# A change to a kernel

A Trainium2 kernel in Tile. Each change is traced through the code before it is run; then its result is given, and at the end why.

## The inputs

From the reference program:

~~~python
D_MODEL = 1024
BATCH = 1
SEQ = 256
DEPTH = 1
N_MEM = 256
EPS = 1e-6
FOX_HEADS = 8
FOX_HEAD_DIM = 64
FOX_WIDTH = FOX_HEADS * FOX_HEAD_DIM
Q_BLOCK = 128
GDN_HEADS = 4
GDN_HEAD_DIM = 128
GDN_WIDTH = GDN_HEADS * GDN_HEAD_DIM
CONV_WIDTH = 4
CHUNK = 64
MIX_WIDTH = FOX_WIDTH + GDN_WIDTH
IN_PROJ_SIZES = (FOX_WIDTH, FOX_WIDTH, FOX_WIDTH, FOX_HEADS,
                 GDN_WIDTH, GDN_WIDTH, GDN_WIDTH, GDN_WIDTH, GDN_HEADS, GDN_HEADS)
IN_PROJ_WIDTH = sum(IN_PROJ_SIZES)
SPLIT_POINTS = tuple(np.cumsum(IN_PROJ_SIZES)[:-1].tolist())
MEM_HEADS = 4
MEM_HEAD_DIM = D_MODEL // MEM_HEADS
D_FF = 2816
FFN_RESIDUAL_WEIGHT = 0.5
CONV_WIDTH_2 = D_MODEL
CONV_TAPS = 31
DIFF_HEADS = 8
DIFF_HEAD_DIM = 64
DIFF_V_DIM = 2 * DIFF_HEAD_DIM
QK_WIDTH = DIFF_HEADS * 2 * DIFF_HEAD_DIM
ATTN_WIDTH = DIFF_HEADS * DIFF_V_DIM
ROPE_THETA = 500000.0
ROPE_DIM = DIFF_HEAD_DIM // 4
IN_SIZES = (CONV_WIDTH_2, CONV_WIDTH_2, QK_WIDTH, QK_WIDTH, ATTN_WIDTH, D_MODEL, D_MODEL)
def setup_inputs(seed=0):
    out = dict(first_inputs(seed))
    for name, value in second_inputs(seed + 1).items():
        if name != "x":
            out[name + "_2"] = value
    return out
def setup_inputs(seed=0):
    import zlib
    import numpy as np
    out = dict(_drawn_inputs(seed))
    spreads = {}
    factors = {'ffn1_post_norm': 3.338,
     'gdn_out_norm': 3.304,
     'mix_post_norm': 2.901,
     'mem_pre_norm': 3.858,
     'mem_kv_norm': 2.733,
     'mem_post_norm': 3.343,
     'ffn2_pre_norm': 4.346,
     'ffn2_post_norm': 6.842,
     'norm1_g_2': 6.874,
     'conv_dw_b_2': 64.0,
     'conv_ln_g_2': 43.695,
     'conv_ln_b_2': 64.0,
     'b_pw2_2': 64.0,
     'q_norm_g_2': 8.0,
     'k_norm_g_2': 8.0,
     'lambda_q1_2': 64.0,
     'lambda_k1_2': 64.0,
     'lambda_q2_2': 8.0,
     'lambda_k2_2': 8.0,
     'subln_g_2': 39.775,
     'norm2_g_2': 6.784,
     'router_bias_2': 8.0}
    for name, (base, spread) in spreads.items():
        noise = np.random.default_rng([zlib.crc32(name.encode()), seed]).standard_normal(out[name].shape)
        drawn = base * np.exp(spread * noise) if base else spread * noise
        out[name] = __import__('jax').numpy.asarray(drawn.astype(out[name].dtype))
    for name, factor in factors.items():
        out[name] = (out[name] * factor).astype(out[name].dtype)
    return out
~~~

## The kernel

This version passes the check below. Parts that the changes do not touch are left out, as marked.

~~~python
import math
from contextlib import ExitStack
import concourse.bass as bass
from concourse import mybir
dt = mybir.dt
F32, F32R, I32 = dt.float32, dt.float32r, dt.int32
AF = mybir.ActivationFunctionType
ALU = mybir.AluOpType
AX = mybir.AxisListType
PSUM = bass.MemoryType.PSUM
P = 128
T = 256
D = 1024
EPS = 1e-6
DFF = 2816
NEG = -1e30
NL, NS = 14, 40
WX, LB = 0, 1
LAMBDA_INIT = 0.8 - 0.6 * math.exp(0.0)
TWO_PI = (6.28125, 0.0019350051879882812, 3.0199159819567533e-07)
COFF, CW = {}, 0
for _n, _w in (("ident", P), ("tri", P), ("triblk", P), ("blk1", P), ("gmask", P), ("lvl", 6 * P),
# ... lines 23 to 28 left out
    def put(name, v):
        o, w = COFF[name]
        c[: v.shape[0], o : o + w] = v
    r, q = np.arange(P)[:, None], np.arange(P)[None, :]
    tri = r <= q
    same = r // 64 == q // 64
# ... lines 35 to 49 left out
def _freqs():
    import numpy as np
    return np.power(500000.0, -np.arange(0, 16, 2) / 16.0).astype(np.float32)[None]
class Net:
    def __init__(self, tc, A, es):
        self.tc, self.nc, self.A, self.es = tc, tc.nc, A, es
        pool = lambda name, bufs, **k: es.enter_context(tc.tile_pool(name=name, bufs=bufs, **k))
# ... lines 57 to 61 left out
        self.ps = pool("ps", 8, space=PSUM)
        nc = self.nc
        self.ident = self.cst.tile([P, P], F32, name="ident")
        nc.sync.dma_start(self.ident, A["consts"][:, :P])
        self.mhalf = self.cst.tile([P, 64], F32, name="mhalf")
        nc.gpsimd.memset(self.mhalf, -0.5)
        self.ones = self.cst.tile([P, P], F32, name="ones")
        nc.gpsimd.memset(self.ones, 1.0)
        self.h = self.cst.tile([P, 2, D], F32, name="h")
    def c(self, name):
        o, w = COFF[name]
        return self.C[:, o - self.C0 : o - self.C0 + w]
    def load_consts(self, pool, first, last):
        self.C0 = COFF[first][0]
        n = sum(COFF[last]) - self.C0
        self.C = pool.tile([P, n], F32, name="C")
        self.nc.scalar.dma_start(self.C, self.A["consts"][:, self.C0 : self.C0 + n])
    def psum(self, name="ps"):
        return self.ps.tile([P, 512], F32, name=name, tag="ps")
    def rstd(self, ss, n, mean, out=None, mul=1.0):
        nc = self.nc
        w = ss.shape[-1]
        o = out if out is not None else self.act.tile([P, w], F32, name="rs", tag="rs", bufs=4)
        nc.gpsimd.tensor_scalar(o, ss, mean, EPS, ALU.mult, ALU.add)
        nc.gpsimd.tensor_tensor(o, o, self.mhalf[: o.shape[0], :w], ALU.pow)
        if mul != 1.0:
            nc.gpsimd.tensor_scalar(o, o, mul, None, ALU.mult)
        return o
    def bcast(self, vec, n=D, tag="gB", bufs=2, eng=None):
        t = self.act.tile([P, n], F32, name=tag, tag=tag, bufs=bufs)
        (eng or self.nc.sync).dma_start(t, vec.broadcast_to([P, n]))
        return t
    def split(self, hi, lo, src):
        self.nc.scalar.copy(hi, src)
        self.nc.vector.tensor_sub(lo, src, hi.bitcast(F32))
    def transpose_split(self, src, hi, lo, t):
        nc = self.nc
        n = src.shape[-1] // P
        pt = self.psum("tp")
        for c in range(n):
            nc.tensor.transpose(pt[:, c * P : (c + 1) * P], src[:, c * P : (c + 1) * P], self.ident)
        pv = pt[:, : n * P].rearrange("p (c t) -> p c t", c=n)
        sl = slice(t * P, (t + 1) * P)
        self.split(hi[:, :, sl], lo[:, :, sl], pv)
    def xT(self, tag="xT", bufs=1, kc=8):
        hi = self.act.tile([P, kc, T], F32R, name=tag + "h", tag=tag + "h", bufs=bufs)
        lo = self.act.tile([P, kc, T], F32R, name=tag + "l", tag=tag + "l", bufs=bufs)
        return hi, lo
    def norm_T(self, src, gain, tag="xT"):
        nc = self.nc
        gB = self.bcast(gain)
        ss = self.act.tile([P, 2, 2], F32, name="ss", tag="ss2", bufs=4)
        for t in range(2):
            for b in range(2):
                jk = self.act.tile([P, 512], F32, name="junk", tag="junk", bufs=1)
# ... lines 117 to 121 left out
        for t in range(2):
            for b in range(2):
                xn = self.act.tile([P, 512], F32, name="xn", tag="xn", bufs=3)
# ... lines 125 to 128 left out
    def post_norm(self, fps, gain, mul):
        nc = self.nc
        gB = self.bcast(gain)
        ss = self.act.tile([P, 2, 2], F32, name="ss2", tag="ss2", bufs=4)
        for t in range(2):
            for b in range(2):
                jk = self.act.tile([P, 512], F32, name="junk", tag="junk", bufs=1)
# ... lines 136 to 138 left out
            for b in range(2):
                s = slice(b * 512, b * 512 + 512)
                tmp = self.act.tile([P, 512], F32, name="xn", tag="xn", bufs=3)
                nc.vector.scalar_tensor_tensor(tmp, fps[t][b], rs, gB[:, s], ALU.mult, ALU.mult)
                nc.vector.tensor_add(self.h[:, t, s], self.h[:, t, s], tmp)
    def gran(self, ap):
        nc = self.nc
        kc, n = ap.shape[0] // P, ap.shape[1]
        raw = self.wraw.tile([P, kc, n], F32, name="wraw", tag="wraw")
        nc.sync.dma_start(raw, ap.rearrange("(c p) n -> p c n", p=P))
        return self.wsplit(raw)
    def wsplit(self, raw):
        kc, n = raw.shape[1:]
        out = []
        st = min(kc, max(1, 1024 // n))
        for c in range(0, kc, st):
            hi = self.whi.tile([P, st, n], F32R, name="whi", tag="whi")
            lo = self.wlo.tile([P, st, n], F32R, name="wlo", tag="wlo")
            self.split(hi, lo, raw[:, c : c + st])
            out += [(hi[:, i], lo[:, i]) for i in range(st)]
        return out
    def lin_tok(self, xT, W, c0, n, ps):
        nc = self.nc
        xh, xl = xT
        K = W.shape[0] // P
# ... lines 164 to 172 left out
    def lin_wide(self, xT, W, last=True):
        nc = self.nc
        xh, xl = xT
        K = W.shape[0] // P
        ps = [[self.psum("lw") for _ in range(2)] for _ in range(2)]
# ... lines 178 to 189 left out
    def load_x(self):
        x = self.A["x"][0].rearrange("(t p) d -> p t d", p=P)
        for t in range(2):
            self.nc.sync.dma_start(self.h[:, t], x[:, t])
    def ffn(self, n):
# ... lines 195 to 197 left out
        with self.tc.tile_pool(name="ffn", bufs=1) as pool:
            hh = pool.tile([P, DFF // P, T], F32R, name="hh")
            hl = pool.tile([P, DFF // P, T], F32R, name="hl")
            for c0 in range(0, DFF, 512):
# ... lines 202 to 207 left out
                for t in range(2):
                    s = pool.tile([P, 512], F32, name="s", tag="s", bufs=3)
# ... lines 210 to 214 left out
    def lin_feat(self, xT, W, c0, ps):
        nc = self.nc
        xh, xl = xT
        K = W.shape[0] // P
# ... lines 219 to 227 left out
    def cols(self, rows, n, name="cols"):
        nc = self.nc
        r = self.act.tile([n, P], F32, name="rowsT", tag="rowsT", bufs=2)
        nc.sync.dma_start(r, rows)
        pt = self.psum("tp")
        nc.tensor.transpose(pt[:, :n], r, self.ident[:n, :n])
        o = self.mp.tile([P, n], F32, name=name)
        nc.vector.tensor_copy(o, pt[:, :n])
        return o
    def w2(self, name):
        return self.mp.tile([P, 4, P], F32, name=name, tag="w2", bufs=20)
    def mixer(self):
        nc, A, tc = self.nc, self.A, self.tc
        W = A["w_in"][0]
        xT = self.norm_T(self.h, A["mix_pre_norm"])
        with tc.tile_pool(name="mix", bufs=1) as mp:
# ... lines 244 to 253 left out
    def gates(self, xT, W):
        nc, A, mp = self.nc, self.A, self.mp
        xh, xl = xT
        w = mp.tile([P, 8, 32], F32, name="wsm")
# ... lines 258 to 260 left out
        wh = mp.tile([P, 8, 32], F32R, name="wsmh")
        wl = mp.tile([P, 8, 32], F32R, name="wsml")
        self.split(wh, wl, w)
        ps = self.psum("gt")
# ... lines 265 to 268 left out
        gt = mp.tile([32, T], F32, name="gt")
# ... lines 270 to 273 left out
        bias = mp.tile([P, 16], F32, name="gbias")
# ... lines 275 to 277 left out
        alog = mp.tile([P, 4], F32, name="alog")
        nc.scalar.dma_start(alog, A["gdn_a_log"].broadcast_to([P, 4]))
        coef = mp.tile([P, 16], F32, name="gcoef")
# ... lines 281 to 283 left out
        sgn = mp.tile([P, 16], F32, name="gsgn")
# ... lines 285 to 287 left out
        mk = lambda n: mp.tile([P, 2, 16], F32, name=n)
# ... lines 289 to 291 left out
        beta = mp.tile([P, 2, 4], F32, name="beta")
# ... lines 293 to 314 left out
        nF = mp.tile([8, T], F32, name="nF")
# ... lines 316 to 322 left out
        Fq = mp.tile([P, 2, 8], F32, name="Fq")
        nc.vector.tensor_copy(Fq, pq[:, 0:16].rearrange("p (t h) -> p t h", t=2))
        gc = mp.tile([P, 2, 2, 4], F32, name="gc")
        nc.vector.tensor_copy(gc, pq[:, 16:32].rearrange("p (a t h) -> p a t h", a=2, t=2))
        gcum, glast = gc[:, 0], gc[:, 1]
        eg = mp.tile([P, 2, 4], F32, name="eg")
        nc.scalar.activation(eg, gcum, AF.Exp)
        etail = mp.tile([P, 2, 4], F32, name="etail")
# ... lines 331 to 333 left out
    def gdn_inputs(self, xT, W, g):
        nc, A, mp = self.nc, self.A, self.mp
# ... lines 336 to 338 left out
        for gi, nm in enumerate(("k", "q", "v")):
# ... lines 340 to 342 left out
            cv = mp.tile([P, 4, T], F32, name="cv", tag="cv", bufs=2)
# ... lines 344 to 351 left out
            for t in range(2):
# ... lines 353 to 362 left out
                jk = self.act.tile([P, 512], F32, name="junk", tag="junk", bufs=1)
                nc.scalar.activation(jk, pt, AF.Square)
                ss = self.act.tile([P, 4], F32, name="ss4", tag="ss4", bufs=4)
# ... lines 366 to 410 left out
    def gdn_decay(self, g, t, out):
        nc, mp = self.nc, self.mp
# ... lines 413 to 418 left out
        DT = self.w2("DT")
# ... lines 420 to 423 left out
        egl = mp.tile([P, 4, 2], F32, name="egl", tag="egl%d" % t)
        nc.scalar.activation(egl, pv[:, :, 63:P:64], AF.Exp)
        out["DT", t], out["egl", t] = DT, egl
    def gdn_inverse(self, t, out):
        nc, mp = self.nc, self.mp
# ... lines 429 to 433 left out
        M = self.w2("M")
        nc.vector.tensor_mul(M, v4(pk), out["DT", t])
        lvl = self.c("lvl")
        TT = self.w2("TT")
        T_ = self.w2("T_")
# ... lines 439 to 463 left out
    def fox_proj(self, xT, W):
        nc, mp = self.nc, self.mp
        qk = []
        for nm, c0, sc in (("q", 0, 0.125), ("k", 512, 1.0)):
            ps = [self.psum("fq") for _ in range(4)]
            self.lin_feat(xT, W, c0, ps)
            d = mp.tile([P, 4, T], F32, name="f" + nm)
# ... lines 471 to 474 left out
        ps = [self.psum("fv") for _ in range(2)]
        self.lin_tok(xT, W, 1024, 512, ps)
        v = mp.tile([P, 2, 512], F32, name="fvv")
# ... lines 478 to 480 left out
    def fox(self, qkv, g, mT):
        nc, mp = self.nc, self.mp
# ... lines 483 to 485 left out
        for hg in range(4):
            s = mp.tile([P, 2, 3 * P], F32, name="fs", tag="fs", bufs=2)
# ... lines 488 to 499 left out
            mx = mp.tile([P, 2, 2], F32, name="fmx", tag="fmx", bufs=2)
            sm = mp.tile([P, 2, 2], F32, name="fsm", tag="fsm", bufs=2)
# ... lines 502 to 508 left out
            for j in range(2):
# ... lines 510 to 518 left out
                pT = mp.tile([P, 3 * P], F32, name="fpT", tag="fpT", bufs=2)
# ... lines 520 to 526 left out
    def gdn(self, g, tk, mT):
        nc, A, mp = self.nc, self.A, self.mp
        v4 = lambda a: a.rearrange("p (h d) -> p h d", h=4)
        gnB = mp.tile([P, P], F32, name="gnB")
        nc.scalar.dma_start(gnB, A["gdn_out_norm"].broadcast_to([P, P]))
        S = None
        for t in range(2):
            TT = tk["TT", t]
# ... lines 535 to 543 left out
            for hf in range(2):
                n, b = 2 * t + hf, 64 * hf
                r = slice(b, b + 64)
                if S is None:
                    vn = u
                else:
# ... lines 550 to 554 left out
                for m in range(4):
                    o = po[r, m * P : (m + 1) * P]
                    if S is not None:
                        nc.tensor.matmul(o, tk["qdT", t][:, m, r], S[:, m], start=True, stop=False)
                    nc.tensor.matmul(o, tk["aT", t][r, m, r], vn[r, m], start=S is None, stop=True)
                if n == 3:
                    break
# ... lines 562 to 564 left out
                S2 = self.w2("S")
                if S is None:
                    nc.vector.tensor_copy(S2, v4(pS))
                else:
# ... lines 569 to 571 left out
                S = S2
            jk = self.act.tile([P, 512], F32, name="junk", tag="junk", bufs=1)
            nc.scalar.activation(jk, po, AF.Square)
            ss = self.act.tile([P, 4], F32, name="ss4", tag="ss4", bufs=4)
            nc.vector.tensor_reduce(ss, v4(jk), AX.X, ALU.add)
            rs = self.rstd(ss, P, 1.0 / P)
            y = self.w2("gy4")
# ... lines 579 to 583 left out
    def memory(self):
        nc, A, tc = self.nc, self.A, self.tc
        with tc.tile_pool(name="mem", bufs=1) as mp:
            m = mp.tile([P, 2, D], F32, name="m")
            nc.sync.dma_start(m, A["mem"][0].rearrange("(t p) d -> p t d", p=P))
            mT = self.norm_T(m, A["mem_kv_norm"])
            W = A["mem_w_kv"][0]
            kT = mp.tile([P, 8, T], F32, name="mkT")
            v = mp.tile([P, 2, D], F32, name="mv")
            qT = mp.tile([P, 8, T], F32, name="mqT")
            def feat(xT, W, dst, sc):
                for c0 in range(0, D, 512):
                    ps = [self.psum("mf") for _ in range(4)]
                    self.lin_feat(xT, W, c0, ps)
                    for j in range(4):
                        nc.scalar.activation(dst[:, c0 // P + j], ps[j][:, :T], AF.Copy, scale=sc)
# ... lines 600 to 608 left out
            for h in range(4):
# ... lines 610 to 614 left out
                p = mp.tile([P, 2, T], F32, name="mp", tag="mp", bufs=2)
                mx = mp.tile([P, 2], F32, name="mmx", tag="mmx", bufs=2)
                sm = mp.tile([P, 2], F32, name="msm", tag="msm", bufs=2)
                pv = ps.rearrange("p (t k) -> p t k", t=2)
                nc.vector.tensor_reduce(mx, pv, AX.X, ALU.max, negate=True)
                for t in range(2):
                    nc.scalar.activation(p[:, t], pv[:, t], AF.Exp, bias=mx[:, t : t + 1],
# ... lines 622 to 630 left out
                pT = mp.tile([P, 2, T], F32, name="mpT", tag="mpT", bufs=2)
                nc.scalar.copy(pT, pp.rearrange("p (k t) -> p k t", k=2))
                po = self.psum("mo")
                for j in range(2):
                    for k in range(2):
                        c = 2 * h + j
                        nc.tensor.matmul(po[:, j * T : (j + 1) * T], v[:, k, c * P : (c + 1) * P], pT[:, k],
                                         start=k == 0, stop=k == 1)
                self.split(oT[0][:, 2 * h : 2 * h + 2], oT[1][:, 2 * h : 2 * h + 2],
                           po.rearrange("p (j t) -> p j t", j=2))
            f = self.lin_wide(oT, A["mem_w_o"][0])
            self.post_norm(f, A["mem_post_norm"], 1.0)
    def ada(self):
        nc, A, tc = self.nc, self.A, self.tc
        self.modc = self.cst.tile([P, 48], F32, name="modc")
        dr = self.es.enter_context(tc.tile_pool(name="dram", bufs=1, space=bass.MemoryType.DRAM))
        raw = dr.tile([1, 6 * D], F32, name="modraw")
        self.modr = dr.tile([48, P], F32, name="modr")
        with tc.tile_pool(name="ada", bufs=1) as mp:
# ... lines 650 to 652 left out
            for g in range(3):
                ps = self.psum("ada")
                for k in range(0, 8):
                    w = self.wraw.tile([P, 2048], F32, name="wraw", tag="wraw")
# ... lines 657 to 660 left out
                for j in range(4):
                    row = mp.tile([1, 512], F32, name="adar", tag="adar", bufs=2)
                    nc.vector.tensor_copy(row, ps[32 * j : 32 * j + 1, :])
                    nc.scalar.dma_start(raw[:, g * 2048 + j * 512 : g * 2048 + (j + 1) * 512], row)
            r = mp.tile([48, P], F32, name="modrow")
            b = mp.tile([48, P], F32, name="brow")
# ... lines 667 to 672 left out
            nc.vector.tensor_copy(self.modc, pt[:, :48])
    def mod_row(self, i, **k):
        return self.bcast(self.modr[8 * i : 8 * i + 8, :].rearrange("c p -> (c p)").unsqueeze(0), **k)
    def norm_mod_T(self, gain, i):
        nc, A = self.nc, self.A
        g = self.act.tile([8, P], F32, name="rowsT", tag="rowsT", bufs=2)
# ... lines 679 to 681 left out
        sc = self.act.tile([P, 8], F32, name="modsc", tag="modsc", bufs=2)
# ... lines 683 to 685 left out
        ss = self.act.tile([P, 2, 2], F32, name="ss", tag="ss2", bufs=4)
        for t in range(2):
            for b in range(2):
                jk = self.act.tile([P, 512], F32, name="junk", tag="junk", bufs=1)
# ... lines 690 to 694 left out
        for t in range(2):
            for b in range(2):
                xn = self.act.tile([P, 512], F32, name="xn", tag="xn", bufs=3)
                nc.vector.tensor_scalar(xn, self.h[:, t, b * 512 : b * 512 + 512], rs[:, t : t + 1], None, ALU.mult)
                pt = self.psum("tp")
                for c in range(4):
                    nc.tensor.transpose(pt[:, c * P : (c + 1) * P], xn[:, c * P : (c + 1) * P], self.ident)
                v = self.act.tile([P, 4, P], F32, name="xn", tag="xn", bufs=3)
                for c in range(4):
                    k = 4 * b + c
                    nc.vector.tensor_scalar(v[:, c], pt[:, c * P : (c + 1) * P], sc[:, k : k + 1], sh[:, k : k + 1],
                                            ALU.mult, ALU.add)
                sl = slice(t * P, (t + 1) * P)
                self.split(hi[:, 4 * b : 4 * b + 4, sl], lo[:, 4 * b : 4 * b + 4, sl], v)
        return hi, lo
    def block(self):
        nc, A, tc = self.nc, self.A, self.tc
        W = A["w_in_2"][0]
        with tc.tile_pool(name="blk", bufs=1) as mp:
# ... lines 714 to 718 left out
            for n, c0 in (("sgc", 5120), ("sga", 6144)):
                s = mp.tile([P, 2, D], F32, name=n)
# ... lines 721 to 731 left out
            for t in range(2):
                for b in range(2):
                    s = slice(b * 512, b * 512 + 512)
                    v = self.act.tile([P, 512], F32, name="xn", tag="xn", bufs=3)
                    nc.vector.tensor_add(v, f[t][b], bB[:, s])
# ... lines 737 to 739 left out
            f = self.lin_wide(mT, A["w_out_2"][0])
            gB = self.mod_row(2)
            self.add_gated(f, gB)
    def add_gated(self, f, gB):
        nc = self.nc
        for t in range(2):
            for b in range(2):
                s = slice(b * 512, b * 512 + 512)
                v = self.act.tile([P, 512], F32, name="xn", tag="xn", bufs=3)
                nc.vector.tensor_mul(v, f[t][b], gB[:, s])
                nc.vector.tensor_add(self.h[:, t, s], self.h[:, t, s], v)
    def conv_in(self, xT, W):
        nc, A, mp = self.nc, self.A, self.mp
# ... lines 753 to 755 left out
        y = mp.tile([P, 8, T], F32, name="cy")
        for b in range(2):
            pb = [self.psum("cb") for _ in range(4)]
            self.lin_feat(xT, W, 1024 + 512 * b, pb)
            u = mp.tile([P, 4, T], F32, name="cu", tag="cu", bufs=2)
# ... lines 761 to 767 left out
                def wcol(i):
                    r = i * 8 + c
                    return w[r // 128][:, r % 128 : r % 128 + 1]
# ... lines 771 to 776 left out
    def conv_norm(self, y):
        nc, A, mp = self.nc, self.A, self.mp
# ... lines 779 to 783 left out
        mu = mp.tile([P, T], F32, name="mu")
# ... lines 785 to 787 left out
        for c in range(8):
            sq = mp.tile([P, T], F32, name="csq", tag="csq", bufs=2)
            nc.scalar.activation(sq, y[:, c], AF.Square)
            nc.tensor.matmul(pv[:, :T], self.ones, sq, start=c == 0, stop=c == 7)
        v, s, q = (mp.tile([P, T], F32, name="cln%d" % i) for i in range(3))
# ... lines 793 to 803 left out
        for c in (0, 4):
            self.split(hi[:, c : c + 4], lo[:, c : c + 4], y[:, c : c + 4])
        return hi, lo
    def rope_tables(self):
        nc, A, mp = self.nc, self.A, self.mp
        pi = mp.tile([P, 2], I32, name="posi")
        nc.scalar.dma_start(pi, A["positions_2"].rearrange("o (t p) -> p (o t)", p=P),
                            allow_slow_non_contiguous=True)
        pf = mp.tile([P, 2], F32, name="posf")
        nc.vector.tensor_copy(pf, pi)
        fr = mp.tile([P, 8], F32, name="freq")
        nc.scalar.dma_start(fr, A["freqs"].broadcast_to([P, 8]))
        mk = lambda n: mp.tile([P, 2, 8], F32, name=n)
# ... lines 817 to 824 left out
        pi32 = 3.1415925
        nc.vector.tensor_scalar(a, a, pi32, -pi32, ALU.min, ALU.max)
        nc.scalar.activation(c, a, AF.Abs)
        nc.vector.tensor_scalar(c, c, -1.0, math.pi / 2, ALU.mult, ALU.add)
# ... lines 829 to 832 left out
    def diff_proj(self, xT, W):
        nc, A, mp = self.nc, self.A, self.mp
        cs, sn = self.rope_tables()
        out = []
        for nm, c0, g, mul in (("q", 2048, "q_norm_g_2", 0.125), ("k", 3072, "k_norm_g_2", 1.0)):
            gB = mp.tile([P, 64], F32, name="qg" + nm)
            nc.scalar.dma_start(gB, A[g].broadcast_to([P, 64]))
            gb = gB.unsqueeze(1).broadcast_to([P, 8, 64])
            dT = mp.tile([P, 8, T], F32, name="d" + nm + "T")
            for b in range(2):
                ps = [self.psum("dq") for _ in range(2)]
                self.lin_tok(xT, W, c0 + 512 * b, 512, ps)
                for t in range(2):
                    v8 = lambda a: a.rearrange("p (g d) -> p g d", g=8)
                    jk = self.act.tile([P, 512], F32, name="junk", tag="junk", bufs=1)
                    nc.scalar.activation(jk, ps[t], AF.Square)
                    ss = self.act.tile([P, 8], F32, name="ss8", tag="ss8", bufs=2)
                    nc.vector.tensor_reduce(ss, v8(jk), AX.X, ALU.add)
                    rs = self.rstd(ss, 64, 1.0 / 64, mul=mul)
                    x = mp.tile([P, 8, 64], F32, name="dx", tag="dx", bufs=2)
# ... lines 853 to 857 left out
                    r = [mp.tile([P, 8, 8], F32, name="rp%d" % i, tag="rp%d" % i) for i in range(4)]
# ... lines 859 to 869 left out
        v = mp.tile([P, 2, D], F32, name="dv")
# ... lines 871 to 876 left out
    def diff_attn(self, at, sg):
        nc, A, mp = self.nc, self.A, self.mp
        qT, kT, v = at
        lam = []
        for i in ("1", "2"):
            a = mp.tile([P, 64], F32, name="la" + i)
            b = mp.tile([P, 64], F32, name="lb" + i)
            nc.scalar.dma_start(a, A["lambda_q%s_2" % i].broadcast_to([P, 64]))
            nc.scalar.dma_start(b, A["lambda_k%s_2" % i].broadcast_to([P, 64]))
            e = mp.tile([P, 1], F32, name="le" + i)
            nc.vector.tensor_mul(a, a, b)
            nc.vector.tensor_reduce(e, a, AX.X, ALU.add)
            nc.scalar.activation(e, e, AF.Exp)
            lam.append(e)
        nl = mp.tile([P, 1], F32, name="nlam")
        nc.vector.tensor_sub(nl, lam[1], lam[0])
        nc.vector.tensor_scalar(nl, nl, -LAMBDA_INIT, None, ALU.add)
        gB = mp.tile([P, P], F32, name="slB")
        nc.scalar.dma_start(gB, A["subln_g_2"].broadcast_to([P, P]))
        self.load_consts(mp, "fmask", "fmask")
        fm = self.C
        spans = ((0, 0, P), (1, P, 3 * P))
        for hg in range(2):
            po = [self.psum("do") for _ in range(2)]
            for j in range(4):
                h = hg * 4 + j
                s = mp.tile([P, 2, 3 * P], F32, name="ds", tag="ds", bufs=2)
                mx = mp.tile([P, 2, 2], F32, name="dmx", tag="dmx", bufs=2)
                sm = mp.tile([P, 2, 2], F32, name="dsm", tag="dsm", bufs=2)
                for m in range(2):
                    r = slice(64 * m, 64 * m + 64)
                    pS = self.psum("ds")
                    for t, a, e in spans:
# ... lines 910 to 912 left out
                for t, a, e in spans:
                    nc.vector.tensor_reduce(mx[:, t], s[:, :, a:e], AX.X, ALU.max, negate=True)
                for m in range(2):
                    for t, a, e in spans:
# ... lines 917 to 927 left out
                aT = mp.tile([P, 3 * P], F32, name="daT", tag="daT", bufs=2)
                nc.scalar.copy(aT, pp[:, : 3 * P])
                vh = lambda t: v[:, t, h * P : (h + 1) * P]
                o = slice(j * P, (j + 1) * P)
                nc.tensor.matmul(po[0][:, o], aT[:, 0:P], vh(0), start=True, stop=True)
                nc.tensor.matmul(po[1][:, o], aT[:, P : 2 * P], vh(0), start=True, stop=False)
                nc.tensor.matmul(po[1][:, o], aT[:, 2 * P :], vh(1), start=False, stop=True)
            for t in range(2):
                v4 = lambda a: a.rearrange("p (h d) -> p h d", h=4)
                jk = self.act.tile([P, 512], F32, name="junk", tag="junk", bufs=1)
                nc.scalar.activation(jk, po[t], AF.Square)
                ss = self.act.tile([P, 4], F32, name="ss4", tag="ss4", bufs=4)
                nc.vector.tensor_reduce(ss, v4(jk), AX.X, ALU.add)
                rs = self.rstd(ss, P, 1.0 / P, mul=1.0 - LAMBDA_INIT)
                y = self.act.tile([P, 512], F32, name="xn", tag="xn", bufs=3)
                nc.vector.tensor_mul(v4(y), v4(po[t]), rs.unsqueeze(2).broadcast_to([P, 4, P]))
                nc.vector.tensor_mul(v4(y), v4(y), gB.unsqueeze(1).broadcast_to([P, 4, P]))
                d = sg[:, t, hg * 512 : (hg + 1) * 512]
                nc.vector.tensor_mul(d, d, y)
    def moe(self):
        nc, A, tc = self.nc, self.A, self.tc
        with tc.tile_pool(name="moe", bufs=1) as mp:
            self.mp = mp
            self.load_consts(mp, "tris", "ecol")
            h2T, h2t = self.moe_norm()
            sel, gates = self.route(h2T)
            U = self.units(sel, gates)
            acc = self.shared(h2T)
            self.experts(h2t, U, acc)
            self.overflow(h2t, U)
            self.add_gated(acc, self.mod_row(5))
    def moe_norm(self):
        nc, A, mp = self.nc, self.A, self.mp
        gB = self.bcast(A["norm2_g_2"])
        sB = self.mod_row(4)
        hB = mp.tile([P, 2048], F32, name="shB", tag="xeh", bufs=LB)[:, :D]
        nc.sync.dma_start(hB, self.modr[24:32, :].rearrange("c p -> (c p)").unsqueeze(0).broadcast_to([P, D]))
        nc.vector.scalar_tensor_tensor(gB, sB, 1.0, gB, ALU.add, ALU.mult)
        ss = self.act.tile([P, 2, 2], F32, name="ss", tag="ss2", bufs=4)
        for t in range(2):
            for b in range(2):
                jk = self.act.tile([P, 512], F32, name="junk", tag="junk", bufs=1)
                nc.scalar.activation(jk, self.h[:, t, b * 512 : b * 512 + 512], AF.Square,
                                     accum_out=ss[:, t, b : b + 1])
        nc.vector.tensor_add(ss[:, :, 0], ss[:, :, 0], ss[:, :, 1])
        rs = self.rstd(ss[:, :, 0], D, 1.0 / D)
        hi, lo = self.xT()
        th = mp.tile([P, 2, D], F32R, name="h2h")
        tl = mp.tile([P, 2, D], F32R, name="h2l")
        for t in range(2):
            for b in range(2):
                s = slice(b * 512, b * 512 + 512)
                xn = self.act.tile([P, 512], F32, name="xn", tag="xn", bufs=3)
                nc.vector.scalar_tensor_tensor(xn, self.h[:, t, s], rs[:, t : t + 1], gB[:, s], ALU.mult, ALU.mult)
                nc.vector.tensor_add(xn, xn, hB[:, s])
                self.transpose_split(xn, hi[:, 4 * b : 4 * b + 4], lo[:, 4 * b : 4 * b + 4], t)
                self.split(th[:, t, s], tl[:, t, s], xn)
        return (hi, lo), (th, tl)
    def route(self, h2T):
        nc, A, mp = self.nc, self.A, self.mp
        xh, xl = h2T
        w = mp.tile([P, 8, 64], F32, name="wr")
        nc.scalar.dma_start(w, A["w_router_2"][0].rearrange("(c p) n -> p c n", p=P))
        wh = mp.tile([P, 8, 64], F32R, name="wrh")
        wl = mp.tile([P, 8, 64], F32R, name="wrl")
        self.split(wh, wl, w)
        ps = self.psum("rt")
        for k in range(8):
# ... lines 996 to 998 left out
        lg = mp.tile([64, T], F32, name="lg")
# ... lines 1000 to 1003 left out
        mk = lambda n, w=64: mp.tile([P, 2, w], F32, name=n)
        bB = mp.tile([P, 64], F32, name="rbB")
# ... lines 1006 to 1009 left out
        m8 = mp.tile([P, 2, 8, 8], F32, name="m8")
        for t in range(2):
            for g in range(8):
                nc.vector.max(m8[:, t, g], ch[:, t, 8 * g : 8 * g + 8])
        gs = mk("gs", 8)
        nc.vector.tensor_add(gs, m8[:, :, :, 0], m8[:, :, :, 1])
        c1 = mp.tile([P, 2, 8, 8], F32, name="rk1")
        c2 = mp.tile([P, 2, 8, 8], F32, name="rk2")
        gj = gs.unsqueeze(2).broadcast_to([P, 2, 8, 8])
        gi = gs.unsqueeze(3).broadcast_to([P, 2, 8, 8])
        nc.vector.tensor_tensor(c1, gj, gi, ALU.is_gt)
        nc.vector.tensor_tensor(c2, gj, gi, ALU.is_equal)
        low = self.c("low8").rearrange("p (i j) -> p i j", i=8).unsqueeze(1).broadcast_to([P, 2, 8, 8])
        nc.vector.tensor_mul(c2, c2, low)
        nc.vector.tensor_add(c1, c1, c2)
        gm = mk("gm", 8)
        nc.vector.tensor_reduce(gm, c1, AX.X, ALU.add)
        nc.vector.tensor_scalar(gm, gm, 3.5, None, ALU.is_lt)
        pen = mk("pen", 8)
        nc.vector.tensor_scalar(pen, gm, -1.0, -NEG, ALU.add, ALU.mult)
        g8 = lambda a: a.rearrange("p t (g e) -> p t g e", g=8)
        b8 = lambda a: a.unsqueeze(3).broadcast_to([P, 2, 8, 8])
        nc.vector.tensor_mul(g8(ch), g8(ch), b8(gm))
        nc.vector.tensor_add(g8(ch), g8(ch), b8(pen))
        v8, mr, sel = mk("v8", 8), mk("mr"), mk("sel")
        for t in range(2):
            nc.vector.max(v8[:, t], ch[:, t])
            nc.vector.match_replace(mr[:, t], v8[:, t], ch[:, t], 2.0 * NEG)
        nc.vector.tensor_tensor(sel, mr, ch, ALU.is_lt)
        gates, den = mk("gates"), mp.tile([P, 2], F32, name="den")
        nc.vector.tensor_mul(gates, sel, sc)
        nc.vector.tensor_reduce(den, gates, AX.X, ALU.add)
        nc.vector.reciprocal(den, den)
        for t in range(2):
            nc.vector.tensor_scalar(gates[:, t], gates[:, t], den[:, t : t + 1], 2.5, ALU.mult, ALU.mult)
        return sel, gates
    def units(self, sel, gates):
        nc, mp = self.nc, self.mp
        tris, ones, jrow = self.c("tris"), self.ones, self.c("iota1")
        E, NSUB = 64, 2 * NL + NS
        pp = self.psum("pos")
        nc.tensor.matmul(pp[:, 0:64], tris, sel[:, 0], start=True, stop=True)
        nc.tensor.matmul(pp[:, 64:128], ones, sel[:, 0], start=True, stop=False)
        nc.tensor.matmul(pp[:, 64:128], tris, sel[:, 1], start=False, stop=True)
        pc = self.psum("cnt")
        for t in range(2):
            nc.tensor.matmul(pc[:E, 0:1], sel[:, t], ones[:, 0:1], start=t == 0, stop=t == 1)
        pm = mp.tile([P, 2, E], F32, name="pm")
        nc.vector.scalar_tensor_tensor(pm, pp[:, 0:128].rearrange("p (t e) -> p t e", t=2), 1.0, sel,
                                       ALU.add, ALU.mult)
        pmT, gT = mp.tile([E, T], F32, name="pmT"), mp.tile([E, T], F32, name="gT")
        pt = self.psum("pmT")
        for t in range(2):
            nc.tensor.transpose(pt[:E, t * P : (t + 1) * P], pm[:, t], self.ident)
            nc.tensor.transpose(pt[:E, T + t * P : T + (t + 1) * P], gates[:, t], self.ident)
        nc.vector.tensor_copy(pmT, pt[:E, :T])
        nc.scalar.copy(gT, pt[:E, T:])
        col = lambda n, w=1: mp.tile([E, w], F32, name=n)
        c, n, a, rem = col("cnt"), col("nSL", 2), col("na"), col("rem")
        nc.vector.tensor_copy(c, pc[:E, 0:1])
        nc.vector.tensor_scalar(a, c, 192.5, None, ALU.is_gt)
        nc.vector.scalar_tensor_tensor(n[:, 1:2], c, 64.5, a, ALU.is_gt, ALU.add)
        nc.vector.scalar_tensor_tensor(rem, n[:, 1:2], -128.0, c, ALU.mult, ALU.add)
        nc.vector.tensor_scalar(n[:, 0:1], rem, 0.5, None, ALU.is_gt)
        pi = self.psum("idx")
        nc.tensor.matmul(pi[:E, 0:2], tris[:E, :E], n, start=True, stop=True)
        nc.tensor.matmul(pi[:E, 2:4], ones[:E, :E], n, start=True, stop=True)
        ix = col("ix", 4)
        nc.vector.tensor_copy(ix, pi[:E, 0:4])
        Sel, Off = col("Sel", NSUB), col("Off", NSUB)
        d, g = col("ud", NL), col("ug", NL)
        ix1 = col("ix1", 2)
        nc.vector.tensor_scalar(ix1, ix[:, 0:2], 1.0, None, ALU.add)
        nc.vector.tensor_scalar(d, jrow[:E, :NL], ix1[:, 1:2], None, ALU.subtract)
        nc.vector.tensor_scalar(g, d, n[:, 1:2], None, ALU.is_lt)
        nc.vector.scalar_tensor_tensor(g, d, -0.5, g, ALU.is_gt, ALU.mult)
        nc.vector.scalar_tensor_tensor(d, d, 128.0, g, ALU.mult, ALU.mult)
        for i in range(2):
            nc.vector.tensor_copy(Sel[:, i : 2 * NL : 2], g)
            nc.vector.scalar_tensor_tensor(Off[:, i : 2 * NL : 2], g, 64.0 * i, d, ALU.mult, ALU.add)
        n128 = col("n128")
        nc.vector.tensor_scalar(n128, n[:, 1:2], 128.0, None, ALU.mult)
        nc.vector.tensor_scalar(Sel[:, 2 * NL :], jrow[:E, :NS], ix1[:, 0:1], n[:, 0:1], ALU.is_equal, ALU.mult)
        nc.vector.tensor_scalar(Off[:, 2 * NL :], Sel[:, 2 * NL :], n128, None, ALU.mult)
        pid = self.psum("ids")
        nc.tensor.matmul(pid[:1, :NSUB], self.c("ecol")[:E], Sel, start=True, stop=True)
        ids = mp.tile([1, NSUB], I32, name="ids")
        nc.vector.tensor_copy(ids, pid[:1, :NSUB])
        Pu, gU = self.unit_cols(pmT, gT, Sel, Off, "s")
        return dict(ids=ids, Pu=Pu, gU=gU, pmT=pmT, gT=gT, n=n, ix=ix)
    def unit_cols(self, pmT, gT, Sel, Off, tag):
        nc, mp = self.nc, self.mp
        E, n = Sel.shape
        nOff = mp.tile([E, n], F32, name="nOff" + tag)
        nc.vector.tensor_scalar(nOff, Off, -1.0, None, ALU.mult)
        pu = self.psum("Pu")
        pg = self.psum("gU")
        for t in range(2):
            s = slice(t * P, (t + 1) * P)
            o = slice(t * n, (t + 1) * n)
            nc.tensor.matmul(pu[:, o], pmT[:, s], Sel, start=True, stop=False)
            nc.tensor.matmul(pu[:, o], self.ones[:E], nOff, start=False, stop=True)
            nc.tensor.matmul(pg[:, o], gT[:, s], Sel, start=True, stop=True)
        Pu = mp.tile([P, 2, n], F32, name="Pu" + tag)
        nc.vector.tensor_copy(Pu, pu[:, : 2 * n].rearrange("p (t u) -> p t u", t=2))
        gU = mp.tile([P, 2, n, 2], F32R, name="gU" + tag)
        pv = pg[:, : 2 * n].rearrange("p (t u) -> p t u", t=2)
        self.split(gU[:, :, :, 0], gU[:, :, :, 1], pv)
        return Pu, gU
    def shared(self, h2T):
        nc, A, mp = self.nc, self.A, self.mp
        ps = [self.psum("sh") for _ in range(4)]
        self.lin_feat(h2T, A["w_sh_gu_2"][0], 0, ps)
        hh = mp.tile([P, 2, T], F32R, name="shh")
        hl = mp.tile([P, 2, T], F32R, name="shl")
        for m in range(2):
            s = self.act.tile([P, 512], F32, name="xn", tag="xn", bufs=3)[:, :T]
            nc.scalar.activation(s, ps[m][:, :T], AF.Silu)
            nc.vector.tensor_mul(s, s, ps[m + 2][:, :T])
            self.split(hh[:, m], hl[:, m], s)
        return self.lin_wide((hh, hl), A["w_sh_down_2"][0], last=False)
    def slots(self, h2t, Pu, gU, u0, nb, L):
        nc, mp = self.nc, self.mp
        th, tl = h2t
        ns, n = 2 * nb, 128 * nb
        G = mp.tile([P, 2, 256], F32R, name="G", tag="G", bufs=2)[:, :, :n]
        nc.vector.tensor_tensor(
            G.rearrange("p t (u s) -> p t u s", s=64),
            self.c("iota1")[:, 0:64].unsqueeze(1).unsqueeze(1).broadcast_to([P, 2, ns, 64]),
            Pu[:, :, u0 : u0 + ns].unsqueeze(3).broadcast_to([P, 2, ns, 64]), ALU.is_equal)
        xe = []
        if L:
            xe = [mp.tile([P, 8, 256], F32R, name="xe" + i, tag="xe" + i, bufs=LB)[:, :, :n] for i in "hl"]
        else:
            self.xi = 1 - self.xi
            tag = "xTh" if self.xi else "xTl"
            xe = [self.act.tile([P, 8, 256], F32, name="xe", tag=tag, bufs=1)[:, :, :n]]
        for c in range(0, 8, 2):
            ps = self.psum("gx")
            for i in range(2):
                f = slice((c + i) * P, (c + i + 1) * P)
                j = 0
                for t in range(2):
                    for h in (th, tl):
                        nc.tensor.matmul(ps[:, i * n : (i + 1) * n], h[:, t, f], G[:, t], start=j == 0, stop=j == 3)
                        j += 1
            pv = ps[:, : 2 * n].rearrange("p (i s) -> p i s", i=2)
            if L:
                self.split(xe[0][:, c : c + 2], xe[1][:, c : c + 2], pv)
            elif c % 4:
                nc.vector.tensor_copy(xe[0][:, c : c + 2], pv)
            else:
                nc.scalar.copy(xe[0][:, c : c + 2], pv)
        pg = self.psum("gg")
        for b in range(nb):
            for t in range(2):
                nc.tensor.matmul(pg[:, 4 * b : 4 * b + 4], G[:, t, b * P : (b + 1) * P],
                                 gU[:, t, u0 + 2 * b : u0 + 2 * b + 2].rearrange("p u i -> p (u i)"),
                                 start=t == 0, stop=t == 1)
        gs = mp.tile([P, 2], F32, name="gsl", tag="gsl", bufs=4)
        pv = pg[:, : 4 * nb].rearrange("p (b u i) -> p b u i", b=nb, u=2)
        for i in range(2):
            r = slice(64 * i, 64 * i + 64)
            nc.vector.tensor_reduce(gs[r, :nb], pv[r, :, i], AX.X, ALU.add)
        pt = self.psum("GT")
        for b in range(nb):
            for t in range(2):
                nc.tensor.transpose(pt[:, b * T + t * P : b * T + (t + 1) * P],
                                    G[:, t, b * P : (b + 1) * P].bitcast(F32), self.ident)
        GT = mp.tile([P, 2, T], F32R, name="GT", tag="GT", bufs=4)
        nc.scalar.copy(GT[:, :nb], pt[:, : nb * T].rearrange("p (b t) -> p b t", b=nb))
        return xe, GT, gs
    def expert_weights(self, ids, u):
        nc, A, mp = self.nc, self.A, self.mp
        e = nc.sync.value_load(ids[0:1, u : u + 1], min_val=0, max_val=63)
        gu = A["w_exp_gu_2"][0][bass.ds(e, 1)].rearrange("o (c p) n -> p (o c) n", p=P)
        dn = A["w_exp_down_2"][0][bass.ds(e, 1)].rearrange("o (c p) n -> p (o c) n", p=P)
        out = []
        for i in range(3):
            self.wi += 1
            own = WX > 0 and self.wi % 2
            pool, k = (mp, dict(tag="wx", bufs=WX)) if own else (self.wraw, dict(tag="wraw"))
            sh = [P, 4, 512] if i < 2 else [P, 2, D]
            w = pool.tile(sh, F32, name="wraw", **k)
            nc.sync.dma_start(w, gu[:, 4 * i : 4 * i + 4] if i < 2 else dn)
            out.append(w)
        return out
    def glu(self, ps, gate):
        nc, mp = self.nc, self.mp
        s = mp.tile([P, 256], F32, name="es", tag="es", bufs=3)
        nc.scalar.activation(s, ps[:, :256], AF.Silu)
        nc.vector.scalar_tensor_tensor(s, s, gate, ps[:, 256:], ALU.mult, ALU.mult)
        pt = self.psum("ehT")
        for c in range(2):
            nc.tensor.transpose(pt[:, c * P : (c + 1) * P], s[:, c * P : (c + 1) * P], self.ident)
        return pt[:, :256].rearrange("p (c s) -> p c s", c=2)
    def scatter(self, y, GT, acc, last=False):
        nc, mp = self.nc, self.mp
        for b in range(2):
            yh = mp.tile([P, 512], F32R, name="yh", tag="yh", bufs=2)
            yl = mp.tile([P, 512], F32R, name="yl", tag="yl", bufs=2)
            self.split(yh, yl, y[b])
            for t in range(2):
                g = GT[:, t * P : (t + 1) * P]
                nc.tensor.matmul(acc[t][b], g, yh, start=False, stop=False)
                nc.tensor.matmul(acc[t][b], g, yl, start=False, stop=last)
    def unit_L(self, w, xe, GT, gate, acc, last=False):
        nc, mp = self.nc, self.mp
        xh, xl = xe
        ps = self.psum("eg")
        for k in range(0, 8, 2):
            for i, (hi, lo) in enumerate(self.wsplit(w[k // 4][:, k % 4 : k % 4 + 2])):
                c = k + i
                nc.tensor.matmul(ps, xh[:, c], hi, start=c == 0, stop=False)
                nc.tensor.matmul(ps, xh[:, c], lo, start=False, stop=False)
                nc.tensor.matmul(ps, xl[:, c], hi, start=False, stop=c == 7)
        pt = self.glu(ps, gate)
        hh = mp.tile([P, 2, P], F32R, name="ehh", tag="ehh", bufs=2)
        hl = mp.tile([P, 2, P], F32R, name="ehl", tag="ehl", bufs=2)
        self.split(hh, hl, pt)
        y = [self.psum("y") for _ in range(2)]
        for c in range(2):
            for hi, lo in self.wsplit(w[2][:, c : c + 1]):
                for b in range(2):
                    o = slice(b * 512, b * 512 + 512)
                    nc.tensor.matmul(y[b], hh[:, c], hi[:, o], start=c == 0, stop=False)
                    nc.tensor.matmul(y[b], hh[:, c], lo[:, o], start=False, stop=False)
                    nc.tensor.matmul(y[b], hl[:, c], hi[:, o], start=False, stop=c == 1)
        self.scatter(y, GT, acc, last)
    def unit_S(self, wa, wb, xe, GT, gate, acc, last=False):
        nc, mp = self.nc, self.mp
        ps = self.psum("eg")
        for k in range(8):
            for i, w in ((0, wa), (1, wb)):
                r = slice(64 * i, 64 * i + 64)
                nc.tensor.matmul(ps[r], xe[:, k, r], w[k // 4][:, k % 4], start=k == 0, stop=k == 7)
        pt = self.glu(ps, gate)
        hT = mp.tile([P, 2, P], F32, name="ehT", tag="ehT", bufs=2)
        nc.scalar.copy(hT, pt)
        y = [self.psum("y") for _ in range(2)]
        for b in range(2):
            for c in range(2):
                for i, w in ((0, wa), (1, wb)):
                    r = slice(64 * i, 64 * i + 64)
                    nc.tensor.matmul(y[b][r], hT[:, c, r], w[2][:, c, b * 512 : b * 512 + 512],
                                     start=c == 0, stop=c == 1)
        self.scatter(y, GT, acc, last)
    def experts(self, h2t, U, acc):
        ids, Pu, gU = U["ids"], U["Pu"], U["gU"]
        self.wi, self.xi = 0, 0
        nS = NS // 2
        seq = []
        for i in range(max(NL, nS)):
            seq += [("L", i)] * (i < NL) + [("S", i)] * (i < nS)
        ready = {}
        for q, (kind, i) in enumerate(seq):
            last = q == len(seq) - 1
            L = kind == "L"
            u0 = 2 * i if L else 2 * NL + 2 * i
            if i % 2 == 0:
                nb = min(2, (NL if L else nS) - i)
                ready[kind] = self.slots(h2t, Pu, gU, u0, nb, L)
            xe, GT, gs = ready[kind]
            j = i % 2
            xj = [x[:, :, j * P : (j + 1) * P] for x in xe]
            if L:
                w = self.expert_weights(ids, u0)
                self.unit_L(w, xj, GT[:, j], gs[:, j : j + 1], acc, last)
            else:
                wa = self.expert_weights(ids, u0)
                wb = self.expert_weights(ids, u0 + 1)
                self.unit_S(wa, wb, xj[0], GT[:, j], gs[:, j : j + 1], acc, last)
    def overflow(self, h2t, U):
        pass
    def store(self):
        o = self.A["out"][0].rearrange("(t p) d -> p t d", p=P)
        for t in range(2):
            self.nc.sync.dma_start(o[:, t], self.h[:, t])
def _net(tc, A, stages):
    with ExitStack() as es:
        net = Net(tc, A, es)
        net.load_x()
        if "ffn1" in stages:
# ... lines 1293 to 1307 left out
_NAMES = """x mem ffn1_pre_norm ffn1_w_gate ffn1_w_up ffn1_w_down ffn1_post_norm mix_pre_norm w_in
# ... lines 1309 to 1311 left out
b_pw2_2 q_norm_g_2 k_norm_g_2 lambda_q1_2 lambda_k1_2 lambda_q2_2 lambda_k2_2 subln_g_2 w_out_2
norm2_g_2 w_router_2 router_bias_2 w_exp_gu_2 w_exp_down_2 w_sh_gu_2 w_sh_down_2""".split()
_STAGES = ("ffn1", "mix", "mem", "ffn2", "blk", "moe")
def kernel(**inputs):
# ... lines 1316 to 1321 left out
    for name in _NAMES:
        a = np.ascontiguousarray(inputs[name])
        arrays["in_" + name] = a
        A[name] = nc.dram_tensor("in_" + name, a.shape, dt.from_np(a.dtype), kind="ExternalInput").ap()
    for name, a in (("consts", _consts()), ("freqs", _freqs())):
        arrays["in_" + name] = a
        A[name] = nc.dram_tensor("in_" + name, a.shape, F32, kind="ExternalInput").ap()
    A["out"] = nc.dram_tensor("out_0", (1, T, D), F32, kind="ExternalOutput").ap()
    with tile.TileContext(nc) as tc:
        _net(tc, A, _STAGES)
    r = run_bass_kernel_spmd(nc, [arrays], core_ids=[0])
    return r.results[0]["out_0"]
~~~

## The check

Each version is built for the chip and then run in the instruction-level simulator with its race detector on. The run must end, and the outputs must be finite and agree with the reference within bounds. A version can fail by a data race, a semaphore race, a deadlock, NaN or inf, wrong values, a read of memory that it has not written, or a refusal by the build. The simulator fills memory that was never written with NaN and refuses most reads of bytes that still belong to an earlier tile. Tile gives a tile its slot at its first write; tiles of one tag take their slots in the order in which the code first writes them, while other ready work may be reordered; a deadlock over slots is found when the kernel is built.

## Change 1, to the kernel above

~~~diff
--- before.py
+++ after.py
@@ -954,8 +954,9 @@
             U = self.units(sel, gates)
             acc = self.shared(h2T)
             self.experts(h2t, U, acc)
-            self.overflow(h2t, U)
-            self.add_gated(acc, self.mod_row(5))
+            gB = self.mod_row(5)
+            self.add_gated(acc, gB)
+            self.overflow(h2t, U, gB)
     def moe_norm(self):
         nc, A, mp = self.nc, self.A, self.mp
         gB = self.bcast(A["norm2_g_2"])
@@ -1203,12 +1204,15 @@
         for c in range(2):
             nc.tensor.transpose(pt[:, c * P : (c + 1) * P], s[:, c * P : (c + 1) * P], self.ident)
         return pt[:, :256].rearrange("p (c s) -> p c s", c=2)
+    def ysplit(self, y):
+        yh = self.mp.tile([P, 512], F32R, name="yh", tag="yh", bufs=2)
+        yl = self.mp.tile([P, 512], F32R, name="yl", tag="yl", bufs=2)
+        self.split(yh, yl, y)
+        return yh, yl
     def scatter(self, y, GT, acc, last=False):
-        nc, mp = self.nc, self.mp
+        nc = self.nc
         for b in range(2):
-            yh = mp.tile([P, 512], F32R, name="yh", tag="yh", bufs=2)
-            yl = mp.tile([P, 512], F32R, name="yl", tag="yl", bufs=2)
-            self.split(yh, yl, y[b])
+            yh, yl = self.ysplit(y[b])
             for t in range(2):
                 g = GT[:, t * P : (t + 1) * P]
                 nc.tensor.matmul(acc[t][b], g, yh, start=False, stop=False)
@@ -1235,6 +1239,8 @@
                     nc.tensor.matmul(y[b], hh[:, c], hi[:, o], start=c == 0, stop=False)
                     nc.tensor.matmul(y[b], hh[:, c], lo[:, o], start=False, stop=False)
                     nc.tensor.matmul(y[b], hl[:, c], hi[:, o], start=False, stop=c == 1)
+        if acc is None:
+            return y
         self.scatter(y, GT, acc, last)
     def unit_S(self, wa, wb, xe, GT, gate, acc, last=False):
         nc, mp = self.nc, self.mp
@@ -1279,8 +1285,50 @@
                 wa = self.expert_weights(ids, u0)
                 wb = self.expert_weights(ids, u0 + 1)
                 self.unit_S(wa, wb, xj[0], GT[:, j], gs[:, j : j + 1], acc, last)
-    def overflow(self, h2t, U):
-        pass
+    def overflow(self, h2t, U, gB):
+        nc, mp, tc = self.nc, self.mp, self.tc
+        E = 64
+        n, ix = U["n"], U["ix"]
+        col = lambda nm, w=1: mp.tile([E, w], F32, name="ov" + nm)
+        cnt, nx, xs, ok, nxi = col("c"), col("n", 2), col("x", 3), col("k", 3), mp.tile([1, 1], I32, name="ovi")
+        nc.vector.memset(cnt, 0.0)
+        nc.vector.tensor_scalar(nx[:, 0:1], ix[:, 2:3], -float(NS), 0.0, ALU.add, ALU.max)
+        nc.vector.tensor_scalar(nx[:, 1:2], ix[:, 3:4], -float(NL), 0.0, ALU.add, ALU.max)
+        nc.vector.tensor_add(nxi, nx[0:1, 0:1], nx[0:1, 1:2])
+        nc.vector.tensor_scalar(xs[:, 0:1], ix[:, 0:1], -float(NS), nx[:, 1:2], ALU.add, ALU.add)
+        for i in range(2):
+            nc.vector.tensor_scalar(xs[:, i + 1 : i + 2], ix[:, 1:2], i - float(NL), None, ALU.add)
+            nc.vector.tensor_scalar(ok[:, i + 1 : i + 2], n[:, 1:2], i + 0.5, None, ALU.is_gt)
+        nc.vector.tensor_scalar(ok[:, 0:1], ix[:, 0:1], NS - 0.5, n[:, 0:1], ALU.is_gt, ALU.mult)
+        total = nc.values_load(nxi[0:1, 0:1], min_val=0, max_val=96)
+        with tc.For_i(0, total):
+            hit, sel, off = col("h", 3), col("s", 2), col("o", 2)
+            nc.vector.scalar_tensor_tensor(hit, xs, cnt, ok, ALU.is_equal, ALU.mult)
+            nc.vector.tensor_reduce(sel[:, 0:1], hit, AX.X, ALU.add)
+            nc.vector.tensor_copy(sel[:, 1:2], sel[:, 0:1])
+            nc.vector.scalar_tensor_tensor(off[:, 0:1], hit[:, 0:1], n[:, 1:2], hit[:, 2:3], ALU.mult, ALU.add)
+            nc.vector.tensor_scalar(off[:, 0:1], off[:, 0:1], 128.0, None, ALU.mult)
+            nc.vector.scalar_tensor_tensor(off[:, 1:2], sel[:, 0:1], 64.0, off[:, 0:1], ALU.mult, ALU.add)
+            pid = self.psum("ids")
+            nc.tensor.matmul(pid[:1, :1], self.c("ecol")[:E], sel[:, 0:1], start=True, stop=True)
+            ids = mp.tile([1, 1], I32, name="oid")
+            nc.vector.tensor_copy(ids, pid[:1, :1])
+            Pu, gU = self.unit_cols(U["pmT"], U["gT"], sel, off, "o")
+            xe, GT, gs = self.slots(h2t, Pu, gU, 0, 1, True)
+            w = self.expert_weights(ids, 0)
+            y = self.unit_L(w, xe, GT[:, 0], gs[:, 0:1], None)
+            for b in range(2):
+                yh, yl = self.ysplit(y[b])
+                for t in range(2):
+                    ps = self.psum("ov")
+                    g = GT[:, 0, t * P : (t + 1) * P]
+                    nc.tensor.matmul(ps, g, yh, start=True, stop=False)
+                    nc.tensor.matmul(ps, g, yl, start=False, stop=True)
+                    s = slice(b * 512, b * 512 + 512)
+                    v = self.act.tile([P, 512], F32, name="xn", tag="xn", bufs=3)
+                    nc.vector.tensor_mul(v, ps, gB[:, s])
+                    nc.vector.tensor_add(self.h[:, t, s], self.h[:, t, s], v)
+            nc.vector.tensor_scalar(cnt, cnt, 1.0, None, ALU.add)
     def store(self):
         o = self.A["out"][0].rearrange("(t p) d -> p t d", p=P)
         for t in range(2):
~~~

### Trace

1. The diff, hunk by hunk.
- `moe`: `gB = self.mod_row(5)` (tag `gB`, bufs 2) is named. `overflow` moves after `add_gated` and receives `gB`.
- `ysplit` and `scatter`: the `yh`/`yl` allocation (bufs 2) and the split move into a helper.
- `unit_L`: returns the two PSUM tiles `y` when `acc is None`.
- `overflow`, before the loop: new [64, w] tiles `ovc`, `ovn`, `ovx`, `ovk`, an I32 [1,1] tile `ovi`, and `values_load`.
- `overflow`, in `tc.For_i(0, total)`: new tiles `ovh`, `ovs`, `ovo`, `oid`, `nOffo`, `Puo`, `gUo`. Reused tags are `ps`, `G`, `xeh`, `xel`, `gsl`, `GT`, `wraw`, `whi`, `wlo`, `es`, `ehh`, `ehl`, `yh`, `yl`, `xn`. It reads `h2t`, `pmT`, `gT`, `self.C`, `gB` and updates `self.h`.

2. `moe`, `ysplit` and `unit_L`. `scatter` emits the same instructions in the same order. `experts` always passes a real `acc`, so the early return is not taken there. Is `gB` overwritten before the loop reads it? No call in the loop body reaches `bcast`, so the tile keeps row 5. Adding the overflow term after `add_gated` gives h + gB·acc + gB·ov, which is the gated sum.

3. PSUM slots, tag `ps`, 8 banks. The four `acc` tiles are last read in `add_gated`, before the loop, and no outer PSUM tile is read inside it. One trip allocates `ids`, `Pu`, `gU`, four `gx`, `gg`, `GT`, `eg`, `ehT`, two `y` and four `ov`. Each is evacuated to SBUF right after its matmuls. `y[0]` and `y[1]` are live together. With b=0, `y[1]` and two `ov` tiles are live, which is at most four of eight. No slot cycle forms.

4. SBUF tags held across the loop. `gB` holds one of two slots of its tag, which is not allocated inside. `hB` shares tag `xeh` (`bufs=LB`=1), but its last read is in `moe_norm`. `WX`=0, so all three weight tiles use `wraw`, first read in the order w[0], w[1], w[2]. `yh` with bufs 2 is split twice per trip. `xn` is written, read once and freed. The new tags are a few columns each, so the space sum is skipped. The `bufs` of `wraw`, `whi`, `wlo` are in left-out lines of `__init__`.

5. Written before read. `cnt` is memset. `nx` gets both columns, `xs` gets column 0 and, through i=0,1, columns 1 and 2, and `ok` likewise. `n` and `ix` are fully written in `units`. `sel` and `off` get both columns each trip. In `slots` with nb=1, n=128: `gs[r, :1]` is written for both halves and `gs[:, 0:1]` is read. `GT[:, :1]` is written and `GT[:, 0]` is read. `xe[:, :, :128]` is filled over c=0,2,4,6. `Pu[:, :, 0:2]` matches ns=2. Nothing unwritten is read.

6. Index logic. `ix` columns are exclusive prefix of S, exclusive prefix of L, total S, total L; `d = jrow - ix1` in `units` fixes that reading, with `iota1` starting at 1. `nx` = (max(totS−40,0), max(totL−14,0)). Take totL=16, totS=41, so total=3.
- Trip cnt=0: the expert with ixL+i−14=0 and nL>i hits.
- Trip cnt=1: unit 15 hits, through i=0 or i=1.
- Trip cnt=2: the expert with ixS=40 has xs=40−40+2=2 and ok=1.
- Can an S unit already served hit? `ok[:, 0:1]` requires ixS>39.5, which excludes it. Served L units have negative `xs`.
- Each cnt matches exactly one (expert, column).
- `off0` = 128·(hitS·nL + hitL1): S starts after the L blocks, the second L block starts at 128. `off1` = `off0`+64.
- An S remainder is at most 64 tokens, so the second half matches no position and its `G` columns are zero.
- For a count of 65 to 128, `rem` ≤ 0 and there is no S unit.
The indexing closes. The bound `max_val=96`: totS−40 ≤ 24, and with 2048 assignments totL−14 is under 20.

7. Matmul groups. `ov`: `start=True` then `start=False, stop=True` on a whole bank of its own. `pid[:1, :1]` is a single start/stop matmul with K=64, M=1, N=1, the shape of `pc[:E, 0:1]` in its free size. In `unit_cols` with n=2, t=0 completes its group in columns 0:2 before t=1 starts at 2:4. The Trainium skill, "PSUM — Partial Sum Buffer", states that a first matmul clears written-bits and not data, so columns 0:2 survive. F32R operands have free sizes 128, 4 and 512, all even. `tensor_mul(v, ps, gB[:, s])` takes one PSUM input, as that page requires.

8. Operand legality on VectorE. `tensor_add(nxi, nx[0:1, 0:1], nx[0:1, 1:2])` reads two fp32 inputs at partition 0 and writes I32. The values are small whole numbers, so conversion is exact. `scalar_tensor_tensor(hit, xs, cnt, ok, ...)` has all SBUF inputs starting at partition 0, so the start-partition refusal in the Trainium skill, "VectorE: DVE Perf Modes", is not met. Pointer scalars are fp32 [64,1]. Mixed immediate and pointer scalars in `xs[:, 0:1]` are one of each, with no dtype clash.

9. Same-engine neighbours. The chain `hit`→`sel`→`off` and the update of `cnt` are read-after-write on VectorE; that page warns these need a semaphore. All are tracked tiles outside any critical section, so Tile emits the waits. `cnt` is read first and written last in a trip, and the default back edge drains and barriers all engines. `self.h` is updated before the loop, within it, and read by `store` after it, all as tracked accesses.

10. Register loads. `nc.values_load(nxi[0:1, 0:1])` reads a tile VectorE has just written, and `ovi` is never rewritten. `nc.sync.value_load(ids[0:1, 0:1])` reads `oid`, rewritten each trip by `tensor_copy`. Can trip k+1's write overtake trip k's load? The sync engine issues the three weight DMAs from that register before it reaches the back-edge barrier, so the load is done. Within a trip the read follows the write through the tile dependency. Registers: `experts` loads 14+40=54 values on the sync engine, and the loop adds one plus the bound and counter. The Trainium skill does not say how many registers exist. The loop is entered after those loads have served their DMAs.

11. Trip count. Whether `total` is 0 or positive depends on routing data. At 0 the body is skipped and the result equals the passing version. At a positive count the body adds tokens the passing version dropped, which moves the output toward the reference, by step 6.

12. Weighing. No fault is certain. The possible ones: a build refusal on the dynamic loop (registers, or tags shared across its boundary), a slot deadlock, or a race on register loads. The riskiest new access is `value_load` of `oid`, rewritten each trip; it is closed by the back-edge barrier of `tc.For_i(0, total)`. The slot risk is closed by `self.add_gated(acc, gB)` freeing `acc` before the loop. The version should pass.

Verdict before the run: it passes the check (chance of passing: 62 in 100).

### Result

The version passed the check.

## Why change 1 passed

A near version deadlocked:

~~~text
DeadlockException: Deadlock detected!
Tile ids_13154 (needed by I-13133, BassTileLoopBlock from kernel.py::1304) is waiting for a slot of tag 'ps' of pool 'ps' (bufs=8); only 4 of that tag's slots are held (by lw_8967, lw_8968, lw_8969, lw_8970), but this control-flow block can't start until as many are free as its body uses.
If the tiles on a line above must be live at the same time, raise bufs= for their tag or give some of them another tag.
  line 1378, in kernel: with tile.TileContext(nc) as tc:
~~~

From that version to this one:

~~~diff
--- before.py
+++ after.py
@@ -955,6 +955,7 @@
             acc = self.shared(h2T)
             self.experts(h2t, U, acc)
-            self.overflow(h2t, U)
-            self.add_gated(acc, self.mod_row(5))
+            gB = self.mod_row(5)
+            self.add_gated(acc, gB)
+            self.overflow(h2t, U, gB)
     def moe_norm(self):
         nc, A, mp = self.nc, self.A, self.mp
@@ -1285,5 +1286,5 @@
                 wb = self.expert_weights(ids, u0 + 1)
                 self.unit_S(wa, wb, xj[0], GT[:, j], gs[:, j : j + 1], acc, last)
-    def overflow(self, h2t, U):
+    def overflow(self, h2t, U, gB):
         nc, mp, tc = self.nc, self.mp, self.tc
         E = 64
@@ -1301,5 +1302,4 @@
         nc.vector.tensor_scalar(ok[:, 0:1], ix[:, 0:1], NS - 0.5, n[:, 0:1], ALU.is_gt, ALU.mult)
         total = nc.values_load(nxi[0:1, 0:1], min_val=0, max_val=96)
-        gB = self.mod_row(5)
         with tc.For_i(0, total):
             hit, sel, off = col("h", 3), col("s", 2), col("o", 2)
~~~

The risk was the 8-slot PSUM tag `ps`. The deciding rule comes from the message, not from a skill page: a control-flow block "can't start until as many are free as its body uses".

One trip of `tc.For_i(0, total)` takes 17 tiles of that tag: `ids`, `Pu`, `gU`, four `gx`, `gg`, `GT`, `eg`, `ehT`, two `y` and four `ov`. The accumulator `acc` from `shared` is the 2×2 set `self.psum("lw")` of `lin_wide`, and its last reads are `tensor_mul(v, f[t][b], gB[:, s])` in `add_gated`.

The near version called `self.overflow(h2t, U)` before `self.add_gated(acc, self.mod_row(5))`. At loop entry `lw_8967` to `lw_8970` held 4 slots, leaving 4 free. That was too few for block I-13133, so `ids_13154` waited. Those slots could be released only by reads written after the loop. The build found the deadlock, so no program existed. The message does not print how many slots the body needs; it is more than 4, and likely all 8.

Here `self.add_gated(acc, gB)` precedes `self.overflow(h2t, U, gB)`, so the `lw` tiles are released before entry. The loop does not accumulate into `acc`: it uses fresh `ov` banks and adds `ps`·`gB` into `self.h`, so the reordering keeps the sum. Whether `total` exceeded 0 for these inputs is not shown. On the chip: not run.

The trace in hindsight. Step 3 decided it: `acc` is "last read in `add_gated`, before the loop", repeated in step 12.

Step 3 also counted tiles live at once, "at most four of eight". That is not the builder's test, since the near version had 4 free and still deadlocked.

Step 4 lacked the `bufs` of `wraw`, `whi` and `wlo`. Step 6 inferred `iota1` and `tris` from left-out `_consts`. Step 7's even-size check cites no rule. Step 10's "after those loads have served their DMAs" was a guess.

The pass settles registers, shared tags and slots at build time. It does not show that the body ran, so steps 6 and 10 remain unconfirmed.

To carry over. When adding a `tc.For_i` whose body allocates from a tag that outer tiles also use, list the outer tiles of that tag still to be read after the loop. For the tiles its body allocates, the block can need as many free slots at entry as its body uses, up to the tag's `bufs`, which can exceed the peak of live tiles counted in code order.
